# A change to a kernel

A Trainium2 kernel in raw Bass. Each change is traced through the code before it is run; then its result is given, and at the end why.

## The inputs

From the reference program:

~~~python
D_MODEL = 1024
BATCH = 1
SEQ = 512
DEPTH = 1
DEC_BATCH = 8
DEC_SEQ = 4
PAST_LEN = 2048
PAGE_SIZE = 128
N_HEADS = 8
N_KV_HEADS = 2
HEAD_DIM = 64
GQA_GROUP = N_HEADS // N_KV_HEADS
D_ATTN = N_HEADS * HEAD_DIM
D_CONV = D_MODEL - D_ATTN
D_MIX = D_ATTN + D_CONV
D_KV = N_KV_HEADS * HEAD_DIM
D_IN = D_ATTN + 2 * D_KV + 3 * D_CONV
CONV_WIDTH = 3
WINDOW = 128
BLOCK = 128
N_META = 16
N_BUCKETS = 32
MAX_DISTANCE = 128
D_FF = 2816
DN_ALPHA = (2 * DEPTH) ** 0.25
DN_BETA = (8 * DEPTH) ** -0.25
LN_EPS = 1e-5
kernel_name = "hymba_swa_shortconv_macaron_deepnorm_step"
_drawn_inputs = setup_inputs
def setup_inputs(seed: int = 0) -> dict:
    key = jax.random.key(seed)
    ks = jax.random.split(key, 16)
    nrm = lambda k, shape: jax.random.normal(k, shape, jnp.float32)
    x_prompt = nrm(ks[0], (BATCH, SEQ, D_MODEL))
    x_sample = nrm(ks[1], (DEC_BATCH, DEC_SEQ, D_MODEL))
    cache_k = nrm(ks[2], (DEPTH, DEC_BATCH, WINDOW, N_KV_HEADS, HEAD_DIM))
    cache_v = nrm(ks[3], (DEPTH, DEC_BATCH, WINDOW, N_KV_HEADS, HEAD_DIM)) * DN_BETA
    state_conv = nrm(ks[4], (DEPTH, DEC_BATCH, CONV_WIDTH - 1, D_CONV)) * DN_BETA
    meta_tokens = nrm(ks[5], (N_META, D_MODEL))
    rel_bias = 0.5 * nrm(ks[6], (N_BUCKETS, N_HEADS))
    col_scale = jnp.concatenate([
        jnp.ones((D_ATTN + D_KV,), jnp.float32),
        jnp.full((D_KV,), DN_BETA, jnp.float32),
        jnp.ones((2 * D_CONV,), jnp.float32),
        jnp.full((D_CONV,), DN_BETA, jnp.float32)])
    w_in = nrm(ks[7], (DEPTH, D_MODEL, D_IN)) * (D_MODEL ** -0.5) * col_scale
    conv_w = nrm(ks[8], (DEPTH, CONV_WIDTH, D_CONV)) * (CONV_WIDTH ** -0.5)
    attn_sink = nrm(ks[9], (DEPTH, N_HEADS))
    w_out = nrm(ks[10], (DEPTH, D_MIX, D_MODEL)) * (D_MIX ** -0.5) * DN_BETA
    ffn_w_gate = nrm(ks[11], (DEPTH, 2, D_MODEL, D_FF)) * (D_MODEL ** -0.5)
    ffn_w_up = nrm(ks[12], (DEPTH, 2, D_MODEL, D_FF)) * (D_MODEL ** -0.5) * DN_BETA
    ffn_w_down = nrm(ks[13], (DEPTH, 2, D_FF, D_MODEL)) * (D_FF ** -0.5) * DN_BETA
    ln_g = 1.0 + 0.02 * nrm(ks[14], (DEPTH, 3, D_MODEL))
    ln_b = 0.02 * nrm(ks[15], (DEPTH, 3, D_MODEL))
    return {"x_prompt": x_prompt, "x_sample": x_sample, "cache_k": cache_k,
            "cache_v": cache_v, "state_conv": state_conv, "meta_tokens": meta_tokens,
            "rel_bias": rel_bias, "w_in": w_in, "conv_w": conv_w, "attn_sink": attn_sink,
            "w_out": w_out, "ffn_w_gate": ffn_w_gate, "ffn_w_up": ffn_w_up,
            "ffn_w_down": ffn_w_down, "ln_g": ln_g, "ln_b": ln_b}
def setup_inputs(seed=0):
    import zlib
    import numpy as np
    out = dict(_drawn_inputs(seed))
    spreads = {}
    factors = {'meta_tokens': 3.589, 'rel_bias': 3.87, 'attn_sink': 8.0}
    for name, (base, spread) in spreads.items():
        noise = np.random.default_rng([zlib.crc32(name.encode()), seed]).standard_normal(out[name].shape)
        drawn = base * np.exp(spread * noise) if base else spread * noise
        out[name] = __import__('jax').numpy.asarray(drawn.astype(out[name].dtype))
    for name, factor in factors.items():
        out[name] = (out[name] * factor).astype(out[name].dtype)
    return out
~~~

## The kernel

This version passes the check below. Parts that the changes do not touch are left out, as marked.

~~~python
from contextlib import ExitStack
import numpy as np
import concourse.bass as bass
from concourse import mybir
from concourse.alu_op_type import AluOpType as ALU
ACT = mybir.ActivationFunctionType
F32 = mybir.dt.float32
F32R = mybir.dt.float32r
AX_X = mybir.AxisListType.X
P = 128
D_MODEL = 1024
SEQ = 512
N_META = 16
# ... lines 14 to 22 left out
WINDOW = 128
N_BUCKETS = 32
MAX_DISTANCE = 128
D_FF = 2816
# ... lines 27 to 30 left out
PROMPT = N_META + SEQ
SAMPLE = DEC_BATCH * DEC_SEQ
TOK = PROMPT + SAMPLE
HALF = TOK // 2
KT = D_MODEL // P
FT = D_FF // P
CT = D_CONV // P
XT = 112
N_XT = TOK // XT
LAST_KEYS = PROMPT - WINDOW
# ... lines 41 to 60 stand in the diff
BLOCKS = ((0, 96), (96, 96), (192, 88), (280, 124), (404, 124))
ITEMS = [(b, g) for b in range(len(BLOCKS)) for g in range(N_KV)] + [("s", 0), ("s", 1)]
# ... lines 63 to 70 left out
        for half in range(2):
# ... lines 72 to 75 left out
Y_TILES = [(0, 16, 96), (0, 112, 112), (0, 224, 56), (1, 280, 56), (1, 336, 112), (1, 448, 112)]
# ... lines 77 to 85 left out
CONV_ORDER = [(WI_ORDER[u][1], half) for u, half in WI_STEPS if WI_ORDER[u][0] == "h"]
BG_ORDER = [(WI_ORDER[u][1], half) for u, half in WI_STEPS if WI_ORDER[u][0] == "bg"]
def free_after(n):
    for f in range(2):
# ... lines 90 to 106 stand in the diff
        is_q = U_WI <= n < U_WO and WI_ORDER[n - U_WI][0] == "q"
        total[n % SLOTS] += 48 if U_WO <= n < U_GU[1] else 32 if is_q else 16
# ... lines 109 to 114 stand in the diff
    exact = N_BUCKETS // 2
    df = np.maximum(d, 1).astype(np.float32)
# ... lines 117 to 122 left out
def build(nc, x_prompt, x_sample, cache_k, cache_v, state_conv, meta_tokens, rel_bias, w_in, conv_w,
# ... lines 124 to 127 left out
    with ctx:
        def sb(name, shape, dt=F32, stack=ctx):
            return stack.enter_context(nc.sbuf_tensor(name, shape, dt))
        def sem(name):
            return ctx.enter_context(nc.semaphore(name))
        x_res = sb("x_res", [P, KT, TOK])
        w_raw = sb("w_raw", [P, SLOTS, KT, P])
        w_hi = sb("w_hi", [P, SLOTS, KT, P], F32R)
# ... lines 136 to 145 left out
        warm = sb("warm", [P, 8])
# ... lines 147 to 203 left out
        acc = [ctx.enter_context(nc.psum_tensor(f"acc{i}", [P, 512], F32)) for i in range(4)]
        aux = [ctx.enter_context(nc.psum_tensor(f"aux{i}", [P, 512], F32)) for i in range(4)]
        bias_dram = nc.dram_tensor("bias_dram", (N_HEADS, QMAX, T_W), F32, kind="Internal").ap()
        weights_in = [sem(f"weights_in{i}") for i in range(SLOTS)]
# ... lines 208 to 215 left out
        hi_ready = sem("hi_ready")
        lo_ready = sem("lo_ready")
        lo_pool = sem("lo_pool")
        steps_done = sem("steps_done")
# ... lines 220 to 229 left out
        res_biased = sem("res_biased")
        silu_done = sem("silu_done")
        h_done = sem("h_done")
        h_hi_done = sem("h_hi_done")
        h_ready = sem("h_ready")
        r_done = sem("r_done")
        sum_done = sem("sum_done")
# ... lines 237 to 285 left out
        def cols(half, late=0):
            return slice(N_META if late and not half else half * HALF, (half + 1) * HALF)
        def width(half, late=0):
# ... lines 289 to 313 left out
        def wo_before(k):
            return max(i for i in range(k) if wo_bank(i) == wo_bank(k))
        LN_PIECES = {(1, 2): range(0, 2), (1, 3): range(2, 4), (2, 0): range(4, 6), (2, 1): range(6, 8)}
        WO_PIECES = {10: range(0, 2), 11: range(2, 4), 12: range(4, 6), 13: range(6, 8)}
        POOL_LO = (*range(4), *range(U_WO + 8, U_GU[1] + 4))
        POOL_TILES = 3
# ... lines 320 to 326 stand in the diff
            return 2 * t + b + 1 if t < 3 else 6 + 3 * b + t - 3 + 1
        def y_units(half, pool):
            return [(3 * half + t, b) for t in range(3) for b in range(2) if (t < 2 and b == 0) == pool]
        def x_bank(part, c):
            return (acc + aux)[c] if part == 0 else aux[c % 4]
# ... lines 332 to 336 left out
        def copy_v_tiles(eng, part):
            eng.wait_ge(vt_done, part + 1)
            for i, (slot, src, t0, w) in enumerate(V_TILES[part]):
                last = nc.scalar.activation(v_tok[0:w, slot, :], aux[2 + i // 4][0:w, (i % 4) * P:(i % 4 + 1) * P], ACT.Copy)
            last.then_inc(vt_copied, 1)
# ... lines 342 to 353 left out
        def _(sp):
            def raw_free(n):
                sp.wait_ge(lo_ready, n - SLOTS + 1)
                if n - SLOTS in POOL_LO:
                    sp.wait_ge(lo_pool, pool_count(n - SLOTS))
            def gate_up(f, i, u):
                n0 = U_GU[f] + u
                w = (w_gate, w_up)[u % 2][0, f].rearrange("(k p) n -> p k n", p=P)
                if not isinstance(i, int):
                    sp.wait_ge(lo_ready, n0 + 4 * i - SLOTS + 1)
                elif n0 + 4 * i >= SLOTS:
                    raw_free(n0 + 4 * i)
# ... lines 366 to 372 stand in the diff
                             w[:, DN_CUT[d]:DN_CUT[d + 1], bass.ds(P * c, P)]).then_inc(weights_in[n0 % SLOTS], 16)
            def load_constants():
                for dst, src in ((hot, one_hot), (bias_row, mask_row), (rel_tab, rel_bias),
# ... lines 376 to 379 left out
                    sp.dma_start(dst if isinstance(dst, bass.AP) else dst[:, :], src).then_inc(consts_in, 16)
# ... lines 381 to 384 left out
            def load_tokens(part):
                for t in X_PARTS[part]:
                    first, end = max(t * XT - N_META, 0), min((t + 1) * XT - N_META, SEQ)
                    at = N_META if t == 0 else 0
                    sp.dma_start(x_rows[at:at + end - first, t, :], x_prompt[0, first:end, :]).then_inc(x_in[t], 16)
# ... lines 390 to 394 left out
            def feed_forward(f):
# ... lines 396 to 407 left out
                                 ).then_inc(bias_out, 16)
                with sp.Fori(2, GU_GROUPS) as i:
# ... lines 410 to 416 stand in the diff
                        sp.wait_ge(steps_done, T_DN[1])
                        for row, src in ((g_row, ln_g), (b_row, ln_b)):
# ... lines 419 to 422 left out
            for n, (kind, c) in enumerate(WI_ORDER):
                n += U_WI
                raw_free(n)
                if kind == "q":
                    for g in range(N_KV):
                        at = (GQA * g + c) * HEAD_DIM
                        sp.dma_start(w_raw[:, n % SLOTS, :, g * HEAD_DIM:(g + 1) * HEAD_DIM],
                                     w_in_k[:, :, at:at + HEAD_DIM]).then_inc(weights_in[n % SLOTS], 16)
                else:
                    at = COL0[kind] + c * P
                    sp.dma_start(w_raw[:, n % SLOTS, :, :], w_in_k[:, :, at:at + P]).then_inc(weights_in[n % SLOTS], 16)
                if n == U_WI + 7:
                    sp.wait_ge(steps_done, T_WI)
# ... lines 436 to 482 left out
            for half in range(2):
                d, g = y_units(half, False), y_units(half, True)
                for t, b in d[:2] + g[:1] + d[2:] + g[1:]:
                    _, t0, w = Y_TILES[t]
# ... lines 487 to 489 left out
                    first, end = max(t0, N_META), min(t0 + w, PROMPT)
                    sp.dma_start(y_prompt[0, first - N_META:end - N_META, feats],
                                 y_rows[first - t0:end - t0, t, feats]).then_inc(outputs_out, 16)
                    n_out += 1
                    if t0 + w > PROMPT:
                        sp.dma_start(y_sample.rearrange("b t n -> (b t) n")[:, feats],
                                     y_rows[PROMPT - t0:w, t, feats]).then_inc(outputs_out, 16)
# ... lines 497 to 499 left out
        def _(pe):
            def products(out, slot, ks, rhs_hi, rhs_lo, n, t0=0, ends=(0, KT - 1)):
                for t, k in enumerate(ks, t0):
                    for w, x in ((w_hi, rhs_hi), (w_hi, rhs_lo), (w_lo, rhs_hi)):
                        mm = nc.tensor.matmul(out[:, 0:n], w[:, slot, t, :], x(k),
                                              start=(k == ends[0] and w is w_hi and x is rhs_hi),
                                              stop=(k == ends[1] and w is w_lo))
                return mm
            def unit_split(n):
                pe.wait_ge(lo_ready, n + 1)
# ... lines 510 to 512 left out
                return (lambda k: hi[:, k, cols(half, late)]), (lambda k: lo[:, k, cols(half, late)]), width(half, late)
            def x_operands(half, late):
# ... lines 515 to 522 stand in the diff
                nc.tensor.matmul(aux[0][:, 0:ln_width(L)], mean_of[:, :], x_res[:, KT - 1, ln_cols(L)],
                                 start=False, stop=True).then_inc(mean_done, 1)
            def ln_var(L):
                pe.wait_ge(sq_pool, 3 * (L + 1))
                pe.wait_ge(sq_dve, 3 * (L + 1))
                if L >= 1:
                    pe.wait_ge(std_done, L)
                nc.tensor.matmul(aux[1][:, 0:ln_width(L)], mean_of[:, :], ln_sum[:, L % 2, 0:ln_width(L)], start=True, stop=False)
                nc.tensor.matmul(aux[1][:, 0:ln_width(L)], mean_of[:, :], squares_of(L, 4),
                                 start=False, stop=True).then_inc(var_done, 1)
            def transpose_rows(half, chunks):
# ... lines 534 to 540 stand in the diff
                    if c % 4 == 3:
                        tr.then_inc(rows_t, 1)
            def unit_pair(n, accs, half, x0, run=1, chunks=range(KT)):
                x = x_operands(half, 0)
                for k0 in chunks[::run]:
                    for u in range(2):
# ... lines 547 to 551 left out
                        if k == KT - 1:
                            mm.then_inc(steps_done, 1)
# ... lines 554 to 560 left out
            def gate_up_first(f):
                if f == 0:
                    unit_pair(0, acc[0:2], 0, 0, run=4)
                    tokens(1, range(0, 4))
                    unit_pair(2, acc[2:4], 0, 0, run=4, chunks=range(0, 4))
                    tokens(1, range(4, KT))
                    unit_pair(2, acc[2:4], 0, 0, run=4, chunks=range(4, KT))
                else:
# ... lines 569 to 575 stand in the diff
                            mm = products(acc[v], n % SLOTS, range(k, k + 1), *x_operands(0, f), t0=k)
                            if (v, k) == (0, 1):
                                ln_mean(3)
                            if (v, k) == (2, 0):
                                ln_var(3)
                        mm.then_inc(steps_done, 1)
                for u in (0, 2):
                    pe.wait_ge(silu_done, 44 * f + u // 2 + 1)
                    pe.wait_ge(h_done, 44 * f + u // 2 + 1)
                    unit_pair(U_GU[f] + u, acc[u:u + 2], 1, KT if f == 0 else 2 * KT + KT * 3)
            def gate_up_group(f, i):
                for half in range(2):
                    x = x_operands(half, f)
                    for u in range(4):
                        n0 = U_GU[f] + u
                        if half == 0:
                            pe.wait_ge(lo_ready, n0 + 4 * i + 1)
# ... lines 593 to 647 stand in the diff
                    for c in chunks:
# ... lines 649 to 664 left out
            def wi_step(m):
                u, half = WI_STEPS[m]
                n = U_WI + u
                unit_split(n)
                before = z_before(m)
                if before is not None:
# ... lines 671 to 677 stand in the diff
                    if (m, k) == (0, 2):
                        ln_mean(1)
                    if (m, k) == (2, 0):
                        ln_var(1)
                mm.then_inc(steps_done, 1)
# ... lines 683 to 790 left out
            for k in range(WO_STEPS):
                half, n = k // KT, U_WO + k
                unit_split(n)
                if k % KT == 0:
# ... lines 795 to 801 stand in the diff
                mix = operands(mix_hi, mix_lo, half, 1)
                products(acc[wo_bank(k)], n % SLOTS, range(0, 2), *mix)
                if k == 8:
                    ln_mean(2)
# ... lines 806 to 808 left out
                products(acc[wo_bank(k)], n % SLOTS, range(2, KT), *mix, t0=2).then_inc(steps_done, 1)
# ... lines 810 to 823 left out
        def _(act):
            def weight_hi(n):
                tiles = tiles_of(n)
                act.wait_ge(weights_in[n % SLOTS], ARRIVED[n])
                if n >= SLOTS:
                    act.wait_ge(steps_done, free_after(n - SLOTS))
                nc.scalar.activation(w_hi[:, n % SLOTS, 0:tiles, :], w_raw[:, n % SLOTS, 0:tiles, :],
                                     ACT.Copy).then_inc(hi_ready, 1)
            def gate_up_hi(f, i, u):
                n0 = U_GU[f] + 4 + u
                act.wait_ge(weights_in[n0 % SLOTS], ARRIVED[n0] + 16 * i)
                act.wait_ge(steps_done, free_after(n0 - SLOTS) + 8 * i)
                nc.scalar.activation(w_hi[:, n0 % SLOTS, :, :], w_raw[:, n0 % SLOTS, :, :],
                                     ACT.Copy).then_inc(hi_ready, 1)
# ... lines 838 to 863 left out
            def ln_square(L, chunks=range(KT)):
                for c in chunks:
                    act.wait_ge(centered, KT * L + c + 1)
                    if c < 4 and 3 * L + c // 2:
                        act.wait_ge(sq_pool, 3 * L + c // 2)
                    nc.scalar.activation(squares_of(L, c), x_res[:, c, ln_cols(L)], ACT.Square).then_inc(squared, 1)
            def sqrt_table(L):
                nc.scalar.activation(warm[:, L:L + 1], eps[:, :], ACT.Sqrt)
            def ln_std(L):
                act.wait_ge(var_done, L + 1)
                if L >= 1:
                    act.wait_ge(scaled, KT * L)
                nc.scalar.activation(rstd[:, 0:ln_width(L)], aux[1][:, 0:ln_width(L)], ACT.Sqrt, bias=eps[:, :]).then_inc(std_done, 1)
            def ln_hi(L, chunks):
                for c in chunks:
                    act.wait_ge(scaled, 8 * L + c + 1)
                    b = B0 + 8 * (L // 2) + c
                    nc.scalar.activation(x_hi[:, c, ln_cols(L)], x_res[:, c, ln_cols(L)], ACT.Identity,
                                         bias=coef[:, b:b + 1]).then_inc(x_hi_done, 1)
            def rows_std(t):
                w = Y_TILES[t][2]
                act.wait_ge(mv_done, t + 1)
                nc.scalar.activation(row_std[0:w, t:t + 1], row_mv[0:w, t, 1:2], ACT.Sqrt, bias=eps[0:w, :]
                                     ).then_inc(row_std_done, 1)
            def rows_norm(t, b):
                w = Y_TILES[t][2]
                act.wait_ge(row_shift_done, t + 1)
                act.wait_ge(rows_t, rows_count(t, b))
# ... lines 892 to 928 stand in the diff
                    sqrt_table(3)
                    ln_std(3)
                    silu(f, 0, 0, 0)
                    ln_hi(3, range(0, 4))
                    silu(f, 0, 0, 1)
                    ln_hi(3, range(4, KT))
# ... lines 935 to 943 left out
            def token_copy(part, c):
                cs = x_cols(part)
                act.wait_ge(xt_done, KT * part + c + 1)
                nc.scalar.activation(x_res[:, c, cs], x_bank(part, c)[:, 0:cs.stop - cs.start], ACT.Copy).then_inc(x0_act, 1)
            def token_hi(part, c):
                cs = x_cols(part)
                act.wait_ge((x0_dve, x0_act)[c % 2], (KT * part + c) // 2 + 1)
                nc.scalar.activation(x_hi[:, c, cs], x_res[:, c, cs], ACT.Copy).then_inc(x_hi_done, 1)
# ... lines 952 to 1098 left out
        def _(dve):
            def weight_lo(n, i=0):
                tiles = tiles_of(n)
                if n in POOL_LO:
                    tiles -= POOL_TILES
                dve.wait_ge(hi_ready, n + 1 + SLOTS * i)
                nc.vector.tensor_tensor(w_lo[:, n % SLOTS, 0:tiles, :], w_raw[:, n % SLOTS, 0:tiles, :],
                                        w_hi[:, n % SLOTS, 0:tiles, :].bitcast(F32), ALU.subtract).then_inc(lo_ready, 1)
            def hidden(f, i, half, ab, first=False):
                m0 = 44 * f + 2 * half + ab
                dve.wait_ge(silu_done, m0 + 1 + 4 * i)
                dve.wait_ge(steps_done, T_GU[f] + 4 * half + 2 * ab + 2 + 8 * i)
                if m0 >= 2 or not first:
                    dve.wait_ge(h_hi_done, m0 - 1 + 4 * i)
                    dve.wait_ge(h_ready, m0 - 1 + 4 * i)
                w = width(half, f)
                nc.vector.scalar_tensor_tensor(h_f32[:, ab, 0:w], silu_g[:, ab, 0:w], 0.5, acc[2 * ab + 1][:, 0:w],
                                               ALU.mult, ALU.mult).then_inc(h_done, 1)
            def hidden_lo(f, i, half, ab):
# ... lines 1118 to 1120 left out
                nc.vector.tensor_tensor(h_lo[:, at, cols(half, f)], h_f32[:, ab:ab + 1, 0:width(half, f)],
                                        h_hi[:, at, cols(half, f)].bitcast(F32), ALU.subtract).then_inc(h_ready, 1)
# ... lines 1123 to 1137 left out
            def residual(L, c, bank, step, first=False, last=False):
                half = L % 2
                dve.wait_ge(steps_done, step)
                x = x_res[:, bass.ds(c, 1), ln_cols(L)]
                a = acc[bank][:, 0:ln_width(L)].unsqueeze(1)
                s = ln_sum[:, half:half + 1, 0:ln_width(L)]
# ... lines 1144 to 1156 stand in the diff
                for c in chunks:
                    x = x_res[:, c, ln_cols(L)]
                    nc.vector.tensor_tensor(x, x, aux[0][:, 0:ln_width(L)], ALU.subtract).then_inc(centered, 1)
            def ln_sum_squares(L):
                s = squares_of(L, 4)
                for c in range(5, KT):
                    dve.wait_ge(squared, KT * L + c + 1)
                    if c >= 6:
                        dve.wait_ge(sq_dve, 3 * L + c - 5)
                    nc.vector.tensor_tensor(s, s, squares_of(L, c), ALU.add).then_inc(sq_dve, 1)
            def ln_rstd(L):
                dve.wait_ge(std_done, L + 1)
                nc.vector.reciprocal(rstd[:, 0:ln_width(L)], rstd[:, 0:ln_width(L)]).then_inc(rstd_done, 1)
                dve.wait_ge(rstd_done, L + 1)
# ... lines 1171 to 1183 left out
            def ln_apply(L, chunks):
                for c in chunks:
                    ln_scale(L, [c])
                    if L < 4 and c > chunks[0]:
                        ln_lo(L, [c - 1])
                if L < 4:
                    ln_lo(L, [chunks[-1]])
            def rows_stats(t, b):
                w = Y_TILES[t][2]
                dve.wait_ge(rows_t, rows_count(t, b))
                nc.vector.bn_stats(row_stats[0:w, t, b, :], y_bank(t, b)[0:w, :]).then_inc(stats_done, 1)
                if b:
                    dve.wait_ge(stats_done, rows_count(t, b))
                    nc.vector.bn_aggr(row_mv[0:w, t, :], row_stats[0:w, t, :, :].rearrange("p b s -> p (b s)")
                                      ).then_inc(mv_done, 1)
            def rows_rstd(t):
                w = Y_TILES[t][2]
                dve.wait_ge(row_std_done, t + 1)
                nc.vector.reciprocal(row_rstd[0:w, t:t + 1], row_std[0:w, t:t + 1]).then_inc(row_rstd_done, 1)
                dve.wait_ge(row_rstd_done, t + 1)
                dve.wait_ge(mv_done, t + 1)
                nc.vector.scalar_tensor_tensor(row_shift[0:w, t:t + 1], row_mv[0:w, t, 0:1], -1.0, row_rstd[0:w, t:t + 1],
                                               ALU.mult, ALU.mult).then_inc(row_shift_done, 1)
            def rows_gain(half, i):
                t, b = y_units(half, False)[i]
                w, feats = Y_TILES[t][2], slice(512 * b, 512 * b + 512)
                dve.wait_ge(norm_rows_in, 32)
                dve.wait_ge(mv_done, t + 1)
                nc.vector.scalar_tensor_tensor(y_rows[0:w, t, feats], y_bank(t, b)[0:w, :], row_mv[0:w, t, 0:1],
                                               g_row[0:w, feats], ALU.subtract, ALU.mult).then_inc(rows_gained, 1)
            def rows_out(half, i):
                units = y_units(half, False)
                t, b = units[i]
                w, feats = Y_TILES[t][2], slice(512 * b, 512 * b + 512)
                dve.wait_ge(rows_gained, len(units) * half + i + 1)
                dve.wait_ge(row_rstd_done, t + 1)
# ... lines 1220 to 1273 stand in the diff
                dve.wait_ge(params_t, 2)
                nc.vector.tensor_tensor(bias_row[:, :], bias_row[:, :], aux[1][0:N_HEADS, 0:T_W], ALU.add
                                        ).then_inc(table_ready, 1)
            def feed_forward(f):
                if f == 1:
                    ln_center(3)
# ... lines 1280 to 1289 left out
                with dve.Fori(1, GU_GROUPS - 1) as i:
                    gate_up_group(f, i, lambda u: weight_lo(U_GU[f] + 4 + u, i))
                gate_up_group(f, GU_GROUPS - 1, lambda u: weight_lo(U_DN[f] + u))
# ... lines 1293 to 1298 stand in the diff
                nc.vector.tensor_copy(x_res[:, c, cs], x_bank(part, c)[:, 0:cs.stop - cs.start]).then_inc(x0_dve, 1)
            def token_lo(part, c):
# ... lines 1301 to 1329 left out
            def conv_input(m):
                u, half = WI_STEPS[m]
                c = WI_ORDER[u][1]
                dve.wait_ge(steps_done, T_WI + m + 1)
# ... lines 1334 to 1337 left out
                if half == 0:
                    last = nc.vector.tensor_tensor(u_p[:, c, 2:2 + HALF], cg, src[:, 0:HALF], ALU.mult)
                else:
                    n = PROMPT - HALF
                    nc.vector.tensor_tensor(u_p[:, c, 2 + HALF:2 + PROMPT], cg[:, 0:n], src[:, 0:n], ALU.mult)
                    last = nc.vector.tensor_tensor(
# ... lines 1344 to 1360 left out
            def mask_and_max(a):
# ... lines 1362 to 1376 left out
                else:
                    q0, nq = BLOCKS[b]
                    first = WINDOW - min(WINDOW, q0)
                    for i in range(2):
                        s = aux[i][0:rows, :].rearrange("p (h s) -> p h s", h=2)[:, :, 0:span]
                        last = nc.vector.scalar_tensor_tensor(
# ... lines 1383 to 1393 left out
            def denominators(a):
# ... lines 1395 to 1401 left out
                for h in range(heads):
                    p = probs[0:rows, a % 3, h, 0:span]
                    last = nc.vector.tensor_scalar(p, p, r_den[0:rows, a % 3, h:h + 1], None, ALU.mult)
# ... lines 1405 to 1437 left out
            for m in range(len(WI_STEPS)):
# ... lines 1439 to 1446 left out
                if m == AB - 1:
                    dve.wait_ge(z_act, z_count(AB - 1, "act"))
                    dve.wait_ge(zero_done, 2)
                    for kv in range(N_KV):
                        rows = slice(kv * HEAD_DIM, (kv + 1) * HEAD_DIM)
                        for h in range(GQA):
                            dst = q_diag[rows, :, :].rearrange("p j (b g t) -> p (j b) g t", b=4, t=DEC_SEQ)[:, :, GQA * kv + h]
                            last = nc.vector.tensor_copy(
# ... lines 1455 to 1458 left out
            for k in range(WO_STEPS):
# ... lines 1460 to 1462 left out
                if k % KT == 0:
                    dve.wait_ge(res_biased, KT * (1 + k // KT))
# ... lines 1465 to 1491 left out
        def _(pool):
            def residual_shift(L):
                for c in range(KT):
                    pool.wait_ge(x_ready, KT * (2 + L) + c + 1)
                    b = B0 + 8 * (L // 2) + c
                    x = x_res[:, c, ln_cols(L)]
# ... lines 1498 to 1510 stand in the diff
                nc.gpsimd.tensor_tensor(w_lo[:, n % SLOTS, KT - POOL_TILES:KT, :], w_raw[:, n % SLOTS, KT - POOL_TILES:KT, :],
                                        w_hi[:, n % SLOTS, KT - POOL_TILES:KT, :].bitcast(F32), ALU.subtract
                                        ).then_inc(lo_pool, 1)
            def ln_sum_squares(L):
                s = ln_sum[:, L % 2, 0:ln_width(L)]
                for c in range(1, 4):
                    pool.wait_ge(squared, KT * L + c + 1)
                    if c >= 2:
                        pool.wait_ge(sq_pool, 3 * L + c - 1)
                    nc.gpsimd.tensor_tensor(s, squares_of(L, 0) if c == 1 else s, squares_of(L, c), ALU.add
                                            ).then_inc(sq_pool, 1)
            def convolve(e):
# ... lines 1523 to 1529 left out
                for j in range(3):
                    w = C0 + CT * j + c
                    at = half * HALF + j
                    last = nc.gpsimd.tensor_scalar(taps[:, j, 0:n], u_p[:, c, at:at + n], coef[:, w:w + 1], None, ALU.mult)
                    if half:
                        last = nc.gpsimd.tensor_scalar(
                            taps[:, j, n:HALF].rearrange("p (b t) -> p b t", b=DEC_BATCH),
                            u_s[:, c, :, j:j + DEC_SEQ], coef[:, w:w + 1], None, ALU.mult)
                last.then_inc(taps_done, 1)
# ... lines 1539 to 1593 left out
~~~

## The check

Each version is built for the chip and then run in the instruction-level simulator with its race detector on. The run must end, and the outputs must be finite and agree with the reference within bounds. A version can fail by a data race, a semaphore race, a deadlock, NaN or inf, wrong values, a read of memory that it has not written, or a refusal by the build. The simulator fills memory that was never written with NaN and refuses most reads of bytes that still belong to an earlier tile. The race detector takes semaphore waits and drains, with what follows from them, as order. Queue order serves between TensorE's matmuls and transposes, except in the row-tile case below; on another engine it does not order a compute instruction's write after an earlier compute instruction's read, whatever the distance. It also counts as data races, when nothing orders them, two engines on one PSUM bank and 32-partition quadrant, reads included; two matmuls from different row tiles of one tiling mode into one bank and quadrant; and two Pool instructions in which different Q7 cores both read or both write the same 16 partitions, the cores being counted from each operand's start partition. A wait on an engine's compute instruction covers its earlier compute instructions. Most reads of SBUF or PSUM bytes last written under another tensor's name are refused, padding included.

## Change 1, to the kernel above

~~~diff
--- before.py
+++ after.py
@@ -41,20 +41,22 @@
 SLOTS = 4
 GU_UNITS = 2 * FT
 DN_CUT = (0, 6, 12, 17, 22)
-DN_UNITS = 4 * KT
+DN_SHARED = 4
+DN_UNITS = 4 * (KT + KT - DN_SHARED)
+DN_STEPS = 8 * KT
 WI_ORDER = (("k", 0), ("v", 0), ("q", 0), ("q", 1), ("q", 2), ("q", 3),
             ("cg", 0), ("h", 0), ("cg", 1), ("h", 1), ("bg", 0), ("bg", 1),
             ("cg", 2), ("h", 2), ("cg", 3), ("h", 3), ("bg", 2), ("bg", 3))
 WI_GROUPS = (4, 2, 4, 4, 4)
-U_GU = (0, GU_UNITS + 2 * DN_UNITS + len(WI_ORDER) + 2 * KT)
+U_GU = (0, GU_UNITS + DN_UNITS + len(WI_ORDER) + 2 * KT)
 U_DN = (U_GU[0] + GU_UNITS, U_GU[1] + GU_UNITS)
-U_WI = U_DN[0] + 2 * DN_UNITS
+U_WI = U_DN[0] + DN_UNITS
 U_WO = U_WI + len(WI_ORDER)
-U_END = U_DN[1] + 2 * DN_UNITS
+U_END = U_DN[1] + DN_UNITS
 GU_GROUPS = FT // 2
-T_GU = (0, 2 * GU_UNITS + 2 * DN_UNITS + 2 * len(WI_ORDER) + 2 * KT)
+T_GU = (0, 2 * GU_UNITS + DN_STEPS + 2 * len(WI_ORDER) + 2 * KT)
 T_DN = (T_GU[0] + 2 * GU_UNITS, T_GU[1] + 2 * GU_UNITS)
-T_WI = T_DN[0] + 2 * DN_UNITS
+T_WI = T_DN[0] + DN_STEPS
 T_WO = T_WI + 2 * len(WI_ORDER)
 COL0 = {"q": 0, "k": D_ATTN, "v": D_ATTN + D_KV, "bg": D_ATTN + 2 * D_KV,
         "cg": D_ATTN + 2 * D_KV + D_CONV, "h": D_ATTN + 2 * D_KV + 2 * D_CONV}
@@ -90,17 +92,27 @@
         if U_GU[f] <= n < U_GU[f] + GU_UNITS:
             i, u = divmod(n - U_GU[f], 4)
             return T_GU[f] + 8 * i + 4 + u + 1
-        if U_DN[f] <= n < U_DN[f] + 2 * DN_UNITS:
-            return T_DN[f] + n - U_DN[f] + 1
+        if U_DN[f] <= n < U_DN[f] + DN_UNITS:
+            m = n - U_DN[f]
+            return T_DN[f] + (2 * m + 2 if m < 4 * DN_SHARED else 4 * DN_SHARED + m + 1)
     if n < U_WO:
         return T_WI + WI_STEPS.index((n - U_WI, 1)) + 1
     return T_WO + n - U_WO + 1
 def tiles_of(n):
     for f in range(2):
-        if U_DN[f] <= n < U_DN[f] + 2 * DN_UNITS:
+        if U_DN[f] <= n < U_DN[f] + DN_UNITS:
             d = (n - U_DN[f]) % 4
             return DN_CUT[d + 1] - DN_CUT[d]
     return KT
+def r_count(L, c):
+    if L in (2, 3):
+        return R_FREE + KT * L + c + 1
+    half = L % 2
+    return R_FREE + KT * (L - half) + 1 + (2 * c + half if c < DN_SHARED else DN_SHARED + c + half * (KT - DN_SHARED))
+def sum_count(L, c):
+    if L >= 2:
+        return (KT - 1) * L + c + 1
+    return 1 + (2 * c + L if c < DN_SHARED else DN_SHARED + c + L * (KT - 1 - DN_SHARED))
 def arrived_values():
     total, out = [0] * SLOTS, []
     for n in range(U_END):
@@ -109,6 +121,7 @@
         out.append(total[n % SLOTS])
     return out
 ARRIVED = arrived_values()
+R_FREE = 4
 def bias_constants():
     d = 2 * WINDOW - 1 - np.arange(T_W)
     valid = (d >= 0) & (d <= WINDOW)
@@ -320,7 +333,6 @@
         def pool_count(n):
             return POOL_LO.index(n) + 1
         POOL_SUMS = (2, 3)
-        L0, R0 = 7, 8
         def y_bank(t, b):
             return (aux + acc[2:4])[2 * (t % 3) + b]
         def rows_count(t, b):
@@ -366,7 +378,7 @@
                 sp.dma_start(w_raw[:, n0 % SLOTS, :, :],
                              w[:, :, bass.ds(2 * P * i + (u // 2) * P, P)]).then_inc(weights_in[n0 % SLOTS], 16)
             def down(f, half, c, d):
-                n0 = U_DN[f] + DN_UNITS * half + d
+                n0 = U_DN[f] + (4 * (KT - DN_SHARED) if half else 0) + d
                 w = w_down[0, f].rearrange("(k p) n -> p k n", p=P)
                 sp.wait_ge(lo_ready, n0 + 4 * c - SLOTS + 1)
                 sp.dma_start(w_raw[:, n0 % SLOTS, 0:DN_CUT[d + 1] - DN_CUT[d], :],
@@ -410,7 +422,7 @@
                     for u in range(4):
                         gate_up(f, i, u)
                 for half in range(2):
-                    with sp.Fori(0, KT) as c:
+                    with sp.Fori(DN_SHARED if half else 0, KT) as c:
                         for d in range(4):
                             down(f, half, c, d)
                     if f == 1 and half == 0:
@@ -515,8 +527,8 @@
                 return operands(x_hi, x_lo, half, late)
             def ln_mean(L):
                 half = L % 2
-                pe.wait_ge(sum_done, L0 * (L + 1))
-                pe.wait_ge(r_done, R0 * (L + 1))
+                pe.wait_ge(sum_done, sum_count(L, KT - 2))
+                pe.wait_ge(r_done, r_count(L, KT - 1))
                 if L >= 1:
                     pe.wait_ge(centered, KT * L)
                 nc.tensor.matmul(aux[0][:, 0:ln_width(L)], mean_of[:, :], ln_sum[:, half, 0:ln_width(L)], start=True, stop=False)
@@ -534,7 +546,7 @@
                 order = ([(t, c) for t in range(3) for c in range(KT)] if half == 0 else
                          [(t, c) for c in chunks for t in range(3, 6)])
                 for t, c in order:
-                    pe.wait_ge(r_done, R0 * (4 + half) + c + 1)
+                    pe.wait_ge(r_done, r_count(4 + half, c))
                     _, t0, w = Y_TILES[t]
                     tr = nc.tensor.transpose(y_bank(t, c // 4)[0:w, (c % 4) * P:(c % 4 + 1) * P],
                                              x_res[:, c, t0:t0 + w], ident[:, :])
@@ -569,7 +581,7 @@
                     for v in range(4):
                         n = U_GU[f] + v
                         unit_split(n)
-                        pe.wait_ge(r_done, 3 * R0 + KT - 3 + v)
+                        pe.wait_ge(r_done, r_count(3, KT - 4 + v))
                         for k in range(KT):
                             if v == 0:
                                 pe.wait_ge(x_ready, 4 * KT + k + 1)
@@ -593,55 +605,52 @@
                         m0 = 44 * f + 2 * half + u // 2
                         pe.wait_ge((silu_done, h_done)[u % 2], m0 + 4 * i - 1)
                         products(acc[u], n0 % SLOTS, range(KT), *x).then_inc(steps_done, 1)
-            def down_chunk(f, half, c, c2, loop):
+            def down_unit(f, half, bank, d, n, more=0):
+                pe.wait_ge(lo_ready, n + 1 + more)
                 h = operands(h_hi, h_lo, half, f)
-                for d in range(4):
-                    n0 = U_DN[f] + DN_UNITS * half + d
-                    pe.wait_ge(lo_ready, n0 + 4 * c + 1)
-                    if d == 0 and (loop or half == 1 or c2 != c):
-                        pe.wait_ge(r_done, 32 * f + 8 * half + c - 1)
-                    products(acc[c2], n0 % SLOTS, range(DN_CUT[d], DN_CUT[d + 1]), *h,
-                             ends=(0, FT - 1)).then_inc(steps_done, 1)
-                    if f == 0 and half == 1 and not loop and c == 0 and d == 0:
-                        ln_mean(0)
-                    if f == 0 and half == 1 and not loop and c == 1 and d == 1:
-                        ln_var(0)
-                    if f == 1 and half == 1 and isinstance(c, int):
-                        if (c, d) == (0, 1):
+                products(acc[bank], n % SLOTS, range(DN_CUT[d], DN_CUT[d + 1]), *h,
+                         ends=(0, FT - 1)).then_inc(steps_done, 1)
+            def down(f):
+                pe.wait_ge(h_ready, 44 * f + 40)
+                pe.wait_ge(silu_done, 44 * f + 43)
+                pe.wait_ge(h_done, 44 * f + 43)
+                r0 = R_FREE + 4 * KT * f
+                with pe.Fori(0, DN_SHARED // 2) as i:
+                    for c2 in range(2):
+                        for d in range(4):
+                            for half in range(2):
+                                if d == 0:
+                                    pe.wait_ge(r_done, r0 - 4 + 2 * c2 + half + 1 + 4 * i)
+                                if d == 3:
+                                    pe.wait_ge(h_ready, 44 * f + 42 + 2 * half)
+                                down_unit(f, half, 2 * c2 + half, d, U_DN[f] + 4 * c2 + d, 8 * i)
+                with pe.Fori(0, (KT - DN_SHARED) // 2) as i:
+                    for c2 in range(2):
+                        pe.wait_ge(r_done, r0 + 2 * DN_SHARED + c2 - 1 + 2 * i)
+                        for d in range(4):
+                            down_unit(f, 0, c2, d, U_DN[f] + 4 * (DN_SHARED + c2) + d, 8 * i)
+                for c in range(DN_SHARED, KT):
+                    pe.wait_ge(r_done, r_count(4 * f + 1, c) - 2)
+                    for d in range(4):
+                        down_unit(f, 1, c % 2, d, U_DN[f] + 4 * (KT - DN_SHARED + c) + d)
+                        e = (c - DN_SHARED, d)
+                        if f == 0 and e == (0, 0):
+                            ln_mean(0)
+                        if f == 0 and e == (1, 1):
+                            ln_var(0)
+                        if f == 1 and e == (0, 1):
                             transpose_rows(0, range(KT))
-                        if (c, d) == (KT - 2, 1):
+                        if f == 1 and e == (3, 1):
                             pe.wait_ge(rows_gained, len(y_units(0, False)))
                             pe.wait_ge(rows_normed, len(y_units(0, True)))
-                            transpose_rows(1, range(0, KT - 2))
-                        if (c, d) == (KT - 1, 1):
-                            transpose_rows(1, range(KT - 2, KT - 1))
+                            transpose_rows(1, range(0, KT - 1))
             def feed_forward(f):
                 gate_up_first(f)
                 if f == 0:
                     parameters()
                 with pe.Fori(1, GU_GROUPS) as i:
                     gate_up_group(f, i)
-                pe.wait_ge(h_ready, 44 * f + 42)
-                pe.wait_ge(silu_done, 44 * f + 43)
-                pe.wait_ge(h_done, 44 * f + 43)
-                for c in range(2):
-                    down_chunk(f, 0, c, c, loop=False)
-                with pe.Fori(1, KT // 2) as i:
-                    for c2 in range(2):
-                        down_chunk(f, 0, 2 * i + c2, c2, loop=True)
-                pe.wait_ge(h_ready, 44 * f + 44)
-                for c in range(2):
-                    down_chunk(f, 1, c, c, loop=False)
-                if f == 0:
-                    with pe.Fori(1, KT // 2) as i:
-                        for c2 in range(2):
-                            down_chunk(f, 1, 2 * i + c2, c2, loop=True)
-                else:
-                    with pe.Fori(1, KT // 2 - 1) as i:
-                        for c2 in range(2):
-                            down_chunk(f, 1, 2 * i + c2, c2, loop=True)
-                    for c in range(KT - 2, KT):
-                        down_chunk(f, 1, c, c % 2, loop=True)
+                down(f)
             def tokens(part, chunks):
                 for i, t in enumerate(X_PARTS[part]):
                     pe.wait_ge(x_in[t], 16 * X_DMAS[t])
@@ -671,7 +680,7 @@
                     who = z_reader(before)
                     pe.wait_ge(z_act if who == "act" else z_dve, z_count(before, who))
                 if m < 4:
-                    pe.wait_ge(r_done, R0 + KT - (m == 0))
+                    pe.wait_ge(r_done, r_count(1, KT - 1 - (m == 0)))
                 x = x_operands(half, 0)
                 for k in range(KT):
                     mm = products(acc[z_bank(m)], n % SLOTS, range(k, k + 1), *x, t0=k)
@@ -795,7 +804,7 @@
                     pe.wait_ge(gated_lo, 6 + 2 * half)
                     pe.wait_ge(att_lo, (ITEMS_H0, len(ITEMS))[half])
                 if k >= 3 and k != 11:
-                    pe.wait_ge(r_done, 2 * R0 + wo_before(k) + 1)
+                    pe.wait_ge(r_done, r_count(2, wo_before(k)))
                 elif k == 0:
                     pe.wait_ge(z_dve, z_count(len(WI_STEPS) - 1, "dve"))
                     pe.wait_ge(z_act, z_count(len(WI_STEPS) - 1, "act"))
@@ -892,37 +901,34 @@
                 nc.scalar.activation(y_rows[0:w, t, 512 * b:512 * b + 512], y_bank(t, b)[0:w, :], ACT.Identity,
                                      scale=row_rstd[0:w, t:t + 1], bias=row_shift[0:w, t:t + 1]).then_inc(rows_normed, 1)
             def down(f):
-                for half in range(2):
-                    n0 = U_DN[f] + DN_UNITS * half
-                    if half == 0:
-                        with act.Fori(0, KT) as c:
-                            for d in range(4):
-                                n = n0 + 4 + d
-                                act.wait_ge(weights_in[n % SLOTS], ARRIVED[n] + 16 * c)
-                                act.wait_ge(steps_done, free_after(n - SLOTS) + 4 * c)
-                                nc.scalar.activation(w_hi[:, n % SLOTS, 0:tiles_of(n), :],
-                                                     w_raw[:, n % SLOTS, 0:tiles_of(n), :], ACT.Copy).then_inc(hi_ready, 1)
-                    else:
-                        for c in range(KT):
-                            for d in range(4):
-                                n = n0 + 4 * (c + 1) + d
-                                if n < U_END:
-                                    weight_hi(n)
-                                if f == 1:
-                                    if (c, d) == (1, 3):
-                                        for t in range(3):
-                                            rows_std(t)
-                                    if c == 2 and d < 2:
-                                        rows_norm(*y_units(0, True)[d])
-                                    continue
-                                if (c, d) in ((0, 1), (0, 2)):
-                                    ln_square(0, range(4 * d - 4, 4 * d))
-                                if (c, d) == (0, 3):
-                                    sqrt_table(0)
-                                if (c, d) == (1, 1):
-                                    ln_std(0)
-                                if (c, d) in LN_PIECES:
-                                    ln_hi(0, LN_PIECES[c, d])
+                for n0, steps, chunks in ((U_DN[f] + 4, 8, DN_SHARED), (U_DN[f] + 4 * DN_SHARED + 4, 4, KT - DN_SHARED)):
+                    with act.Fori(0, chunks) as c:
+                        for d in range(4):
+                            n = n0 + d
+                            act.wait_ge(weights_in[n % SLOTS], ARRIVED[n] + 16 * c)
+                            act.wait_ge(steps_done, free_after(n - SLOTS) + steps * c)
+                            nc.scalar.activation(w_hi[:, n % SLOTS, 0:tiles_of(n), :],
+                                                 w_raw[:, n % SLOTS, 0:tiles_of(n), :], ACT.Copy).then_inc(hi_ready, 1)
+                for c in range(KT - DN_SHARED):
+                    for d in range(4):
+                        n = U_DN[f] + 4 * (KT + c + 1) + d
+                        if n < U_END:
+                            weight_hi(n)
+                        if f == 1:
+                            if (c, d) == (1, 3):
+                                for t in range(3):
+                                    rows_std(t)
+                            if c == 2 and d < 2:
+                                rows_norm(*y_units(0, True)[d])
+                            continue
+                        if (c, d) in ((0, 1), (0, 2)):
+                            ln_square(0, range(4 * d - 4, 4 * d))
+                        if (c, d) == (0, 3):
+                            sqrt_table(0)
+                        if (c, d) == (1, 1):
+                            ln_std(0)
+                        if (c, d) in LN_PIECES:
+                            ln_hi(0, LN_PIECES[c, d])
             def feed_forward(f):
                 if f == 1:
                     ln_square(3)
@@ -1144,13 +1150,13 @@
                 nc.vector.scalar_tensor_tensor(x, x, ALPHA, a, ALU.mult, ALU.add).then_inc(r_done, 1)
                 if last or L in POOL_SUMS or L >= 4:
                     return
-                dve.wait_ge(r_done, R0 * L + c + 1)
+                dve.wait_ge(r_done, r_count(L, c))
                 if first:
                     if L >= 2:
                         dve.wait_ge(var_done, L - 1)
                     nc.vector.tensor_copy(s, x).then_inc(sum_done, 1)
                 else:
-                    dve.wait_ge(sum_done, L0 * L + c)
+                    dve.wait_ge(sum_done, sum_count(L, c - 1))
                     nc.vector.tensor_tensor(s, s, x, ALU.add).then_inc(sum_done, 1)
             def ln_center(L, chunks=range(KT)):
                 dve.wait_ge(mean_done, L + 1)
@@ -1220,54 +1226,53 @@
                 nc.vector.scalar_tensor_tensor(y_rows[0:w, t, feats], y_rows[0:w, t, feats], row_rstd[0:w, t:t + 1],
                                                b_row[0:w, feats], ALU.mult, ALU.add).then_inc(y_dve, 1)
             def down(f):
-                for half in range(2):
-                    n0 = U_DN[f] + DN_UNITS * half
-                    L, t0 = 4 * f + half, T_DN[f] + DN_UNITS * half + 4
-                    if f:
-                        dve.wait_ge(res_biased, KT * (3 + half))
-                    if half == 0:
-                        def chunk(c, c2, i=0, **ends):
-                            for d in range(3):
-                                weight_lo(n0 + 4 + 4 * c2 + d, 2 * i)
-                            residual(L, c, c2 % 2, t0 + 4 * c2 + 8 * i, **ends)
-                            weight_lo(n0 + 4 + 4 * c2 + 3, 2 * i)
-                        chunk(0, 0, first=True)
-                        chunk(1, 1)
-                        with dve.Fori(1, KT // 2 - 1) as i:
-                            chunk(2 * i, 0, i)
-                            chunk(2 * i + 1, 1, i)
-                        chunk(KT - 2, KT - 2)
-                        chunk(KT - 1, KT - 1, last=True)
-                    else:
-                        for c in range(KT):
-                            for d in range(4):
-                                n = n0 + 4 * (c + 1) + d
-                                if d == 3:
-                                    residual(L, c, c % 2, t0 + 4 * c, first=c == 0, last=c == KT - 1)
-                                if n < U_END:
-                                    weight_lo(n)
-                                if f == 1:
-                                    if c == 1 and d < 3:
-                                        rows_stats(d, 0)
-                                        rows_stats(d, 1)
-                                    if (c, d) == (1, 3):
-                                        for t in range(3):
-                                            rows_rstd(t)
-                                    if c == 2:
-                                        rows_gain(0, d)
-                                    if c == 3:
-                                        rows_out(0, d)
-                                    if c == KT - 1 and d < 3:
-                                        rows_stats(3 + d, 0)
-                                    continue
-                                if (c, d) == (0, 0):
-                                    ln_center(0)
-                                if (c, d) == (0, 3):
-                                    ln_sum_squares(0)
-                                if (c, d) == (1, 1):
-                                    ln_rstd(0)
-                                if (c, d) in LN_PIECES:
-                                    ln_apply(0, LN_PIECES[c, d])
+                n0, t0 = U_DN[f], T_DN[f]
+                if f:
+                    dve.wait_ge(res_biased, 4 * KT)
+                for c in range(DN_SHARED):
+                    for d in range(4):
+                        if d == 3:
+                            for half in range(2):
+                                residual(4 * f + half, c, 2 * (c % 2) + half, t0 + 8 * c + 7 + half, first=c == 0)
+                        weight_lo(n0 + 4 * (c + 1) + d)
+                t0 += 8 * DN_SHARED
+                for c in range(DN_SHARED, KT):
+                    for d in range(4):
+                        if d == 3:
+                            residual(4 * f, c, c % 2, t0 + 4 * (c - DN_SHARED) + 4, last=c == KT - 1)
+                        weight_lo(n0 + 4 * (c + 1) + d)
+                t0 += 4 * (KT - DN_SHARED)
+                for c in range(KT - DN_SHARED):
+                    for d in range(4):
+                        n = n0 + 4 * (KT + c + 1) + d
+                        if d == 3:
+                            residual(4 * f + 1, DN_SHARED + c, c % 2, t0 + 4 * c + 4, last=DN_SHARED + c == KT - 1)
+                        if n < U_END:
+                            weight_lo(n)
+                        if f == 1:
+                            if c == 1 and d < 3:
+                                rows_stats(d, 0)
+                                rows_stats(d, 1)
+                            if (c, d) == (1, 3):
+                                for t in range(3):
+                                    rows_rstd(t)
+                            if c == 2:
+                                rows_gain(0, d)
+                            if c == 3 and d < 2:
+                                rows_out(0, 2 * d)
+                                rows_out(0, 2 * d + 1)
+                            if (c, d) == (3, 2):
+                                for t in range(3, 6):
+                                    rows_stats(t, 0)
+                            continue
+                        if (c, d) == (0, 0):
+                            ln_center(0)
+                        if (c, d) == (0, 3):
+                            ln_sum_squares(0)
+                        if (c, d) == (1, 1):
+                            ln_rstd(0)
+                        if (c, d) in LN_PIECES:
+                            ln_apply(0, LN_PIECES[c, d])
             def parameters():
                 dve.wait_ge(params_t, 1)
                 nc.vector.tensor_copy(coef[:, 0:60], aux[0][:, 0:60]).then_inc(coef_ready, 1)
@@ -1293,6 +1298,7 @@
                 down(f)
             nc.vector.memset(mean_of[:, :], 1.0 / D_MODEL).then_inc(memset_done, 1)
             nc.vector.memset(eps[:, :], LN_EPS).then_inc(memset_done, 1)
+            nc.vector.memset(warm[:, 0:1], 0.0).then_inc(r_done, R_FREE)
             def token_copy(part, c):
                 cs = x_cols(part)
                 dve.wait_ge(xt_done, KT * part + c + 1)
@@ -1498,13 +1504,13 @@
                     nc.gpsimd.tensor_scalar(x, x, coef[:, b:b + 1], None, ALU.add).then_inc(res_biased, 1)
             def residual_sum(L, c):
                 s = ln_sum[:, L % 2, 0:ln_width(L)]
-                pool.wait_ge(r_done, R0 * L + c + 1)
+                pool.wait_ge(r_done, r_count(L, c))
                 if c == 1:
                     pool.wait_ge(var_done, L - 1)
                     nc.gpsimd.tensor_tensor(s, x_res[:, 0, ln_cols(L)], x_res[:, 1, ln_cols(L)], ALU.add
                                             ).then_inc(sum_done, 2)
                 else:
-                    pool.wait_ge(sum_done, L0 * L + c)
+                    pool.wait_ge(sum_done, sum_count(L, c - 1))
                     nc.gpsimd.tensor_tensor(s, s, x_res[:, c, ln_cols(L)], ALU.add).then_inc(sum_done, 1)
             def weight_lo(n):
                 pool.wait_ge(hi_ready, n + 1)
~~~

### Trace

1. Hunks in order.
   - Constants: `DN_SHARED = 4`, `DN_UNITS = 48`, `DN_STEPS = 64`, and the `U_*`/`T_*` tables.
   - `free_after`, `tiles_of`, new `r_count`/`sum_count`, `R_FREE = 4`; `L0, R0` removed.
   - SP `down`: unit index and loop start.
   - PE: `ln_mean`, `transpose_rows` and `gate_up_first` waits; `down_unit`/`down` on acc[0..3]; the z and WO waits.
   - ACT `down`: w_hi, steps_done.
   - DVE: `residual` waits; `down` unrolled; new memset of `warm[:, 0:1]` adding 4 to r_done.
   - Pool `residual_sum`: waits.

2. Numbers. U_DN = (44, 170), U_WI = 92, U_WO = 110, U_GU[1] = 126, U_END = 218. T_DN = (88, 292), T_WI = 152. The 64 steps per down phase are unchanged. Units 0..15 are chunks 0..3 for both halves, 16..31 are half 0 chunks 4..7, and 32..47 are half 1 chunks 4..7.
   SP half 1, c = 4, d = 0: `U_DN[f] + 16 + 0 + 4 * c` gives unit 32. At c = 7, d = 3 it gives 47. The raw slot waits for lo_ready of unit n-4. This agrees.

3. `free_after`. PE issues d, then half, so unit m < 16 ends at step 2m+2. For m = 16 the formula gives 16+16+1 = 33, the first step after 32; m = 47 gives 64.
   ACT loop one covers units 4..19 with `steps * c` = 8c. At c = 3, d = 3 it waits T_DN+8+24 = T_DN+32, which is unit 15 done. Loop two covers units 20..35 from T_DN+33+d+4c, freeing units 16..31. The unrolled part covers 36..47 and then the next phase's first four (n = 92..95 for f = 0); f = 1 stops at U_END. DVE `weight_lo` covers 4..19, 20..35 and 36 on. All agree.

4. PE `lo_ready`. Shared: `U_DN[f] + 4 * c2 + d + 1 + 8 * i` is unit 4c+d for c = 2i+c2. Second loop: 16+4c2+d+8i. Third: U_DN+4(4+c)+d, which at c = 4 is 32. Slots follow n % 4, and i moves n by 8, so the slot is fixed in the loop body.

5. r_done order on DVE for f = 0: the memset gives 4; c0 L0 5, c0 L1 6, through c3 L1 12; L0 c4..7 13..16; L1 c4..7 17..20.
   `r_count(0, 3)` = 11, `r_count(0, 4)` = 13, `r_count(1, 4)` = 17, `r_count(1, 7)` = 20. L = 2 starts at 21, L = 3 at 29, L = 4 at 37. `gate_up_first` now waits 33+v against 29+v before, the 4 being R_FREE. The WO wait likewise shifts by 4.

6. Bank reuse. Shared i = 0 waits 1..4, met by the memset. i = 1: c = 2 half 0 waits 5, the residual that read acc[0]; half 1 waits 6, c = 3 waits 7 and 8. Second loop: c = 4 waits 11 on acc[0], last read at count 9; c = 5 waits 12 on acc[1], last read at 10; c = 6 waits 13, c = 7 waits 14, both exact. Third loop: c = 4 waits 15 (L0 c6, acc[0]), c = 5 waits 16, c = 6 waits 17. For f = 1, r0 = 36 shifts all by 32.
   Residual steps: shared `t0 + 8 * c + 7 + half` is the d = 3 step of each half, on bank 2(c%2)+half. The later ones are t0+32+4 and so on, on bank c%2. While DVE reads one bank, PE writes another.

7. Are acc[2] and acc[3] free at shared c = 1? The opening waits reach only `44 * f + 43` on silu_done and h_done, covering acc[0] and acc[1]; the last group's readers of acc[2], acc[3] make the 44th increments. But before c = 1, c = 0, d = 3, half 1 waits h_ready 44f+44. That increment belongs to `hidden_lo` of the last pair, which reads the `h_f32` that `hidden` wrote; `hidden` read acc[3] and waited silu_done for the ACT read of acc[2]. The wait on a DVE instruction covers the earlier one. Closed.

8. Is `h_ready` 44f+40 enough for d = 0..2? Group i makes hidden tiles 2i and 2i+1, so 40 covers tiles 0..19 in both halves. d = 2 ends at tile 16. d = 3 reads 17..21 after 42 for half 0 and 44 for half 1, in the order half, then ab. Closed.

9. Accumulation. Two groups are open at once, half 0 and half 1, in different banks. `start` falls at k = 0, inside d = 0, once per bank. The Trainium skill's PSUM page says `first_mm` clears only the written bank's zero region, so neither group loses its sum. Closed.

10. sum_done: L0 and L1 alternate 1..8, then L0 c4..6 is 9..11 and L1 12..14. `sum_count(0, 6)` = 11, `sum_count(1, 6)` = 14, `sum_count(1, 3)` = 8. The sums go to different `ln_sum` rows. Pool at L = 2, c = 1 adds 2 giving 16, equal to `sum_count(2, 1)`.

11. Deadlock, f = 0 tail. `ln_mean(0)` follows unit 32 and needs r 16, issued before DVE's `weight_lo` of unit 35. DVE blocks in `ln_center(0)` after lo 36; PE needs nothing later to reach the mean. `ln_var(0)` follows unit 37, whose lo comes at DVE (0,1); `ln_sum_squares` at (0,3) precedes `ln_rstd` at (1,1), and ACT squares at (0,1),(0,2). The (0,3) residual needs unit 35 only. LN_PIECES end at (2,1), within four chunks.

12. f = 1 tail. `transpose_rows(0)` writes aux, and it writes acc[2], acc[3] after waiting `r_count(4, 7)` = 48, above 44, the last reader of acc[3]. Down then uses acc[0..1] only. Gains run at c = 2 and outs 0..3 at c = 3, d < 2. PE at e (3,1) waits rows_gained 4 and rows_normed 2, both issued without later PE help, then transposes chunks 0..6. Chunk 6 needs the c = 2 residual, issued.
    DVE `rows_stats(3..5, 0)` at (3,2) waits rows_t 7..9, raised at chunk 3. It reads the b = 0 banks while PE writes chunks 4..6 to b = 1 banks. Chunk 7 was outside the old block too; its transposition is in lines left out.

13. `res_biased` is now waited to 32 at the start of down. `residual_shift` waits x_ready up to 48 for its last pass, and PE itself waits for that x_ready in gate/up, so Pool needs no down step on the printed lines. It also orders the earlier half 1 writes of x_res.

14. The memset writes `warm[:, 0:1]`, which ACT writes in `sqrt_table(0)`. ACT reaches that after steps_done waits on down units, and PE waited on r_done before those units. Ordered. Any other user of that column stands in lines left out. All r_done increments printed are on DVE, so no wait can be met by unordered increments.

15. Weighing: no fault found. The riskiest new access is the PE write of acc[2], acc[3] at shared c = 1, closed by `pe.wait_ge(h_ready, 44 * f + 42 + 2 * half)`. Remaining risk is unseen uses of the renumbered counters. The forecast is a pass.

Verdict before the run: it passes the check (chance of passing: 86 in 100).

### Result

The version passed the check.

## Why change 1 passed

A near version deadlocked:

~~~text
DeadlockException: Deadlock detected!
simulate(): machine quiescent with 53 timeline(s) still parked — deadlock:
  core 0 I-1611: parked on SemWait { wait: SyncWait { sync_type: semaphore, id: 117, ant_name: Some("lo_ready"), wait_mode: sem_ge_imm, wait_value: Some(77), wait_reg: None }, receive_overhead_ns: 29 }
  core 0 I-1628: parked on Device
~~~

From that version to this one:

~~~diff
--- before.py
+++ after.py
@@ -379,5 +379,5 @@
                              w[:, :, bass.ds(2 * P * i + (u // 2) * P, P)]).then_inc(weights_in[n0 % SLOTS], 16)
             def down(f, half, c, d):
-                n0 = U_DN[f] + DN_UNITS * half + d
+                n0 = U_DN[f] + (4 * (KT - DN_SHARED) if half else 0) + d
                 w = w_down[0, f].rearrange("(k p) n -> p k n", p=P)
                 sp.wait_ge(lo_ready, n0 + 4 * c - SLOTS + 1)
~~~

The place where this most easily breaks is the unit number that SP uses for the second half. In the passing version, half 1 runs c = 4..7, so `n0 = U_DN[f] + (4 * (KT - DN_SHARED) if half else 0) + d`, with the `4 * c` of the next lines added, gives, for f = 0, c = 4, d = 0, 44 + 16 + 16 = 76. The line `sp.wait_ge(lo_ready, n0 + 4 * c - SLOTS + 1)` then asks for 73, which unit 72 supplies.

The near version keeps `DN_UNITS * half`. There the same trip gives 44 + 48 + 16 = 108, and SP waits for 105. Only units 0..75 have been loaded, so `lo_ready` stops at 76. PE reaches the first half 1 unit, 76, and `pe.wait_ge(lo_ready, n + 1 + more)` asks for 77. That is the value in the message: `wait_value: Some(77)`, likely PE's wait.

Unit 76 needs SP's load, and SP needs counts that only units 76 and later can give. Slots do not differ, since 48 and 16 are both multiples of `SLOTS`. The near version's fault is therefore in the wait alone.

The rule comes from the code: a value that SP waits for must be reachable without the loads that SP issues behind that wait.

On a chip. No chip run of this version is shown, and a pass in the simulator leaves that open.

The trace in hindsight. The forecast was right. Step 2 decided it: it ran SP's `down` at c = 4, d = 0 and at c = 7, d = 3, obtained units 32 and 47, and tied the slot wait to unit n-4, which is the line the near version has wrong. Step 4 gave the matching PE numbers. Step 15 ranked the acc[2], acc[3] write as riskiest; step 7 closes that one properly.



Steps 12, 13 and 14 rest partly on left-out lines: the transposition of chunk 7, the calls of `residual_shift` with PE's later `x_ready` waits, and other uses of `warm`. The pass settles these doubts for the simulator only.

To carry over. When a change merges loops and renumbers shared counters, recompute each producer's base together with its new loop start, and check that the first wait of the restarted loop is reachable without the work that its engine issues behind it.
